# A change to a kernel

A Trainium2 kernel in Tile. Each change is traced through the code before it is run; then its result is given, and at the end why.

## The inputs

From the reference program:

~~~python
D_MODEL = 1024
BATCH = 1
SEQ = 256
DEPTH = 1
CHUNK = 64
Q_BLOCK = 128
ATT_WIDTH = D_MODEL // 2
ATT_HEAD_DIM = 64
ATT_HEADS = ATT_WIDTH // (2 * ATT_HEAD_DIM)
LRU_WIDTH = D_MODEL - ATT_WIDTH
LRU_BLOCKS = 8
LRU_BLOCK_DIM = LRU_WIDTH // LRU_BLOCKS
LRU_C = 8.0
CONV_WIDTH = 4
IN_COLS = 3 * ATT_WIDTH + 2 * LRU_WIDTH
N_EXPERTS = 32
TOP_K = 4
D_EXPERT = D_MODEL
SWIGLU_LIMIT = 7.0
SWIGLU_ALPHA = 1.702
EXPERT_BLOCK = 256
ALPHA = (2.0 * DEPTH) ** 0.25
BETA = (8.0 * DEPTH) ** -0.25
LN_EPS = 1e-5
SUBLN_EPS = 1e-5
kernel_name = "hybrid_diffattn_rglru_moe_deepnorm"
~~~

The reference program's inputs, by name, type and shape:

~~~text
x: float32 [1, 256, 1024]
ln0_g: float32 [1024]
ln0_b: float32 [1024]
w_in: float32 [1, 1024, 2560]
conv_w: float32 [1, 4, 512]
conv_b: float32 [1, 512]
w_rg_a: float32 [1, 8, 64, 64]
b_rg_a: float32 [1, 8, 64]
w_rg_x: float32 [1, 8, 64, 64]
b_rg_x: float32 [1, 8, 64]
lru_lambda: float32 [1, 512]
lam_q1: float32 [1, 64]
lam_k1: float32 [1, 64]
lam_q2: float32 [1, 64]
lam_k2: float32 [1, 64]
subln_g: float32 [1, 128]
w_out: float32 [1, 1024, 1024]
ln1_g: float32 [1, 1024]
ln1_b: float32 [1, 1024]
w_router: float32 [1, 1024, 32]
b_router: float32 [1, 32]
w_gu: float32 [1, 32, 1024, 2048]
b_gu: float32 [1, 32, 2048]
w_down: float32 [1, 32, 1024, 1024]
b_down: float32 [1, 32, 1024]
ln2_g: float32 [1, 1024]
ln2_b: float32 [1, 1024]
~~~

## The kernel

This version passes the check below. Parts that the changes do not touch are left out, as marked.

~~~python
import math
from contextlib import ExitStack
import concourse.bass as bass
import concourse.tile as tile
from concourse import mybir
from concourse._compat import with_exitstack
from concourse.masks import make_identity
F32 = mybir.dt.float32
F32R = mybir.dt.float32r
I32 = mybir.dt.int32
AF = mybir.ActivationFunctionType
OP = mybir.AluOpType
AX = mybir.AxisListType
ENG = mybir.EngineType
P = 128
D = 1024
T = 256
NT = T // P
KT = D // P
H = 4
NE = 32
CAP = 64
OCAP = 32
ALPHA = 2.0 ** 0.25
EPS = 1e-5
LAM_INIT = 0.8 - 0.6 * math.exp(-0.0)
BIG = 1e30
BIGGEST = 3.4028234663852886e38
NW1 = 12
NW2 = 7
NW3 = 2
LATE = 13
NPRE = 7
SLOTS = (0, 0, 0, 0, 0, 0, 0, 3, 0, 1, 2, 4, 0, 0, 6, 0, 0, 7, 5, 8, 9)
NH = 12
NOF = (T - CAP) // OCAP
WARM = (9, 0, 2, 2)
SB = 4
LOP = ((0, 2, 3), (1, 3), (1, 3), (0, 1, 3), (0, 1, 2, 3), (0, 2), (1,))
RING = 1024
TKW = dict(schedule_with_timeline_sim=True)
GROUPS = [[e, e + 1] for e in range(0, NE, 2)]
@with_exitstack
def trunk(ctx, tc, x, ln0_g, ln0_b, w_in, conv_w, conv_b, w_rg_a, b_rg_a, w_rg_x, b_rg_x,
          lru_lambda, lam_q1, lam_k1, lam_q2, lam_k2, subln_g, w_out, ln1_g, ln1_b,
          w_router, b_router, w_gu, b_gu, w_down, b_down, ln2_g, ln2_b, out):
    nc = tc.nc
    ctx.enter_context(tc.manual_schedule(engines={ENG.PE, ENG.SP}))
    V, A, PE, G, SP = nc.vector, nc.scalar, nc.tensor, nc.gpsimd, nc.sync
    PSUM = bass.MemoryType.PSUM
    keep = ctx.enter_context(tc.tile_pool(name="keep", bufs=1))
    wpool = ctx.enter_context(tc.tile_pool(name="wpool", bufs=NW1, reuse_waits="tile"))
    sb, sa, sr = ExitStack(), ExitStack(), ExitStack()
    pb = sb.enter_context(tc.tile_pool(name="pb", bufs=1, side="right"))
    pr = sr.enter_context(tc.tile_pool(name="pr", bufs=1, side="right"))
    pa = sa.enter_context(tc.tile_pool(name="pa", bufs=1))
    s1p, s2p = ExitStack(), ExitStack()
    psp = s1p.enter_context(tc.tile_pool(name="psp", bufs=4, space=PSUM, side="right"))
    pss = s2p.enter_context(tc.tile_pool(name="pss", bufs=2, space=PSUM))
    wpool2 = []
    def f32(ap):
        return ap.bitcast(F32)
    def ps1(name):
        return psp.tile([P, 512], F32, tag="ps", name=name)
    def ps2(name):
        return pss.tile([P, 2, 512], F32, tag="sc", name=name)
    acc = [keep.tile([P, D], F32, name=f"acc{t}") for t in range(NT)]
    def kunit(t, name, shape=(P, D)):
        return keep.tile(list(shape), F32, tag=f"K{t}", name=name)
    def unit(tag, name, shape=(P, 4, T), dtype=F32):
        return pa.tile(list(shape), dtype, tag=tag, name=name)
    def wtile(name, pool=0):
        return (wpool, *wpool2)[pool].tile([P, 2048], F32, tag=f"w{pool}", name=name)
    def load_in(c, parts=1):
        src = w_in[0][:, c * 512:(c + 1) * 512].rearrange("(j p) n -> p j n", p=P)
        ws = []
        for h in range(2):
            w = wtile(f"win{c}_{h}").rearrange("p (j n) -> p j n", j=4)
            n = 4 // parts
            for i in range(0, 4, n):
                SP.dma_start(w[:, i:i + n], src[:, 4 * h + i:4 * h + i + n])
            ws.append(w)
        return ws
    def load_out(c):
        ws = []
        for h in range(2):
            w = wtile(f"wout{c}_{h}").rearrange("p (j n) -> p j n", j=2)
            o = c * 512 + h * 256
            SP.dma_start(w, w_out[0][o:o + 256, :].rearrange("(j p) n -> p j n", p=P))
            ws.append(w)
        return ws
    def in_pair(c, jp):
        return win[c][jp // 2][:, 2 * (jp % 2):2 * (jp % 2) + 2]
    tmps = [pa.tile([P, 2, T], F32, tag="s", bufs=SB, name=f"xn{k2}") for k2 in range(SB)]
# ... lines 95 to 101 left out
    distm = pa.tile([P, 384], F32, name="distm")
    lamt = pa.tile([1, 6, 64], F32, name="lamt")
    lamr, lam2 = lamt[:, 0:4], lamt[:, 4:6]
    rows_d = pa.tile([16, P], F32, tag="rows", name="rows_d")
    rows_c = pa.tile([32, P], F32, tag="rows", name="rows_c")
    rows_1 = keep.tile([16, P], F32, name="rows_1")
    row_s = pa.tile([1, P], F32, name="row_s")
    xf = x.rearrange("b (t p) d -> p (b t) d", p=P)
    xt = [kunit(t, f"x{t}") for t in range(NT)]
    for t in range(NT):
        for n in range(2):
            SP.dma_start(xt[t][:, n * 512:(n + 1) * 512], xf[:, t, n * 512:(n + 1) * 512])
    for i, r in enumerate((ln0_g, ln0_b)):
        SP.dma_start(rows_d[8 * i:8 * i + 8, :], r.rearrange("(k c) -> k c", c=P))
    win, wout = {}, {}
    win[0] = load_in(0, 2)
    win[1] = load_in(1)
    for i, l in enumerate((lam_q1, lam_k1, lam_q2, lam_k2)):
        SP.dma_start(lamr[:, i, :], l)
    win[3] = load_in(3)
    SP.dma_start(rows_c[0:16, :], conv_w[0].rearrange("w (b c) -> (w b) c", c=P))
    SP.dma_start(rows_c[16:20, :], conv_b.rearrange("o (b c) -> (o b) c", c=P))
    SP.dma_start(rows_c[20:24, :], b_rg_a[0].rearrange("(b two) d -> b (two d)", two=2))
    SP.dma_start(rows_c[24:28, :], b_rg_x[0].rearrange("(b two) d -> b (two d)", two=2))
    SP.dma_start(rows_c[28:32, :], lru_lambda.rearrange("o (b c) -> (o b) c", c=P))
    G.memset(wg, 0.0)
    for i, w in enumerate((w_rg_a, w_rg_x)):
        s = w[0].rearrange("(b two) c d -> two c b d", two=2)
        for g in range(2):
            SP.dma_start(wg[g * 64:(g + 1) * 64, i, :, g * 64:(g + 1) * 64], s[g])
    for i, r in enumerate((ln1_g, ln1_b)):
        SP.dma_start(rows_1[8 * i:8 * i + 8, :], r[0].rearrange("(k c) -> k c", c=P))
    SP.dma_start(row_s, subln_g)
    win[2] = load_in(2)
    win[4] = load_in(4)
    wout[0] = load_out(0)
    wr = pb.tile([P, KT, NE], F32, name="wr")
    SP.dma_start(wr, w_router[0].rearrange("(j p) e -> p j e", p=P))
    br = pb.tile([1, NE], F32, name="br")
    SP.dma_start(br, b_router)
    bgu = pa.tile([P, 512], F32, tag="atto", name="bgu")
    bgs = [keep.tile([P, 512], F32R, name=f"bgu{i}") for i in range(2)]
    for q in range(4):
        SP.dma_start(bgu[q * 32:(q + 1) * 32, :], b_gu[0][:, q * 512:(q + 1) * 512])
    wout[1] = load_out(1)
    nchunk = [0]
    W = {}
    seq = [(e, h) for e in range(NE - 2) for h in range(NH)]
    seq += [(NE - 2 + i // KT, i % KT) for i in range(2 * KT)]
    seq += [(e, h) for e in (NE - 2, NE - 1) for h in range(KT, NH)]
    seq.insert(LATE * NH + KT, (LATE, NH))
    def load_chunk():
        i = nchunk[0]
        nchunk[0] += 1
        if i >= len(seq):
            return
        e, h = seq[i]
        w = wtile(f"we{e}_{h}", SLOTS[i % len(SLOTS)])
        if h < KT:
            SP.dma_start(w, w_gu[0, e][h * P:(h + 1) * P, :])
        elif h == NH:
            SP.dma_start(w[:NE, :D], b_down[0])
        else:
            w = w.rearrange("p (g n) -> p g n", g=2)
            s = w_down[0, e].rearrange("(g k p) n -> p g k n", g=2, p=P)[:, :, h - KT]
            for g in (slice(0, 1), slice(1, 2)) if i >= len(seq) - 2 else (slice(0, 2),):
                SP.dma_start(w[:, g], s[:, g])
        W[e, h] = w
    def w_dn(e, k, c0, n):
        return W[e, KT + k % 4][:, k // 4, c0:c0 + n]
    for _ in range(NPRE):
        load_chunk()
    ident = keep.tile([P, P], F32, name="ident")
    make_identity(nc, ident)
    warm = keep.tile([P, 1], F32, name="warm")
    eps_t = keep.tile([P, 1], F32, name="eps_t")
    V.memset(eps_t, EPS)
    zero_t = keep.tile([P, 1], F32, name="zero_t")
    V.memset(zero_t, 0.0)
    A.activation(warm, eps_t, AF.Sqrt)
    ones = keep.tile([P, P], F32, name="ones")
    G.memset(ones, 1.0)
    G.iota(distm[:, 0:128], pattern=[[-1, 128]], base=0, channel_multiplier=1,
           allow_small_or_imprecise_dtypes=True)
    G.iota(distm[:, 128:384], pattern=[[-1, 256]], base=128, channel_multiplier=1,
           allow_small_or_imprecise_dtypes=True)
    before = pb.tile([P, P], F32, name="before")
    G.memset(before, 1.0)
    G.affine_select(out=before, in_=before, pattern=[[1, P]], compare_op=OP.is_gt, fill=0.0,
                    base=0, channel_multiplier=-1)
    iota2 = keep.tile([P, 2, CAP], F32, name="iota2")
    G.iota(iota2, pattern=[[0, 2], [1, CAP]], base=1, channel_multiplier=0,
           allow_small_or_imprecise_dtypes=True)
    sq = {}
    def ln_var(st, name, pool):
        mv = pool.tile([P, 2], F32, tag="mv", bufs=2, name=f"mv_{name}")
        V.bn_aggr(mv, st)
        rs = pool.tile([P, 1], F32, tag="rs", bufs=2, name=f"rs_{name}")
        sq[name] = A.activation(rs, mv[:, 1:2], AF.Sqrt, bias=eps_t, scale=1.0)
        return mv, rs
    def ln_finish(st, name, pool):
        mv, rs = ln_var(st, name, pool)
        V.reciprocal(rs, rs)
        return mv, rs
    def split(hi, src, lo, eng=None, act=True):
        if act:
            A.activation(hi, src, AF.Copy)
        else:
            V.tensor_copy(hi, src)
        return (eng or V).tensor_sub(lo, src, f32(hi))
    def bcast_row(ps, rows, j, start=True, stop=True):
        PE.matmul(ps, ident[:16, j:j + 1].to_broadcast([16, P]), rows, start=start, stop=stop, skip_group_check=True)
    def small_transpose(dst, src, ps, rows):
        PE.matmul(ps[:, :rows], src, ident[:rows, :rows], start=True, stop=True)
        V.tensor_copy(dst, ps[:, :rows])
    def pieces(name):
        return [pr.tile([P, 1024], F32R, tag=tag, bufs=n, name=f"{tag}{name}") for tag, n in (("hi", 4), ("lo", 3))]
    halves = {}
    def f32hi(c, jp):
        halves[c, jp] = [t.rearrange("p (j n) -> p j n", j=2) for t in pieces(f"{c}_{jp}")]
        return halves[c, jp][0]
    def split_lo(c, jp):
        hi, lo = halves[c, jp]
        (G if jp in LOP[c] else V).tensor_sub(lo, in_pair(c, jp), f32(hi))
    def split_in(c):
        last = None
        for jp in range(4):
            hi, lo = [t.rearrange("p (j n) -> p j n", j=2) for t in pieces(f"{c}_{jp}")]
            i = split(hi, in_pair(c, jp), lo, G if jp in LOP[c] else V)
            halves[c, jp] = hi, lo
            if jp not in LOP[c]:
                last = i
        return last
    def split_out(c):
        for j in range(4):
            if (c, j) == (1, 3):
                hi = pr.tile([P, 1024], F32R, tag="hi", bufs=4, name="hio1_3")
                lo = keep.tile([P, D], F32R, tag="K1", name="loo1_3")
            else:
                hi, lo = pieces(f"o{c}_{j}")
            split(hi, wout[c][j // 2][:, j % 2], lo, G if j in LOP[5 + c] else V)
            halves[5 + c, j] = hi, lo
    lps = [ps2(f"lnb{i}") for i in range(2)]
    wps = [lps[1][:, i] for i in range(2)]
    def busy(n, ps=None):
        for i in range(n):
            PE.matmul(wps[0][:, :P] if ps is None else ps, ident, ident, start=True, stop=True)
    busy(WARM[0])
    gb = pa.tile([P, 2, KT], F32, name="gb")
    hold = pr.tile([P, 1024], F32R, tag="hi", bufs=4, name="hold")
    V.memset(f32(hold[:, 0:1]), 0.0)
    xh = pr.tile([P, KT, T], F32R, tag="xh", name="xh")
    pst = [psp.tile([P, 2, T], F32, tag="ps", name=f"xT{k2}") for k2 in range(4)]
    st0 = [pa.tile([P, 2, 6], F32, tag="st", bufs=2, name=f"st0_{t}") for t in range(NT)]
    def stats(t, h):
        V.bn_stats(st0[t][:, h], xt[t][:, h * 512:(h + 1) * 512])
    def rows_n(t, mv, rs):
        V.tensor_scalar(xt[t], xt[t], mv[:, 0:1], rs, op0=OP.subtract, op1=OP.mult)
        for k in range(KT):
            PE.transpose(pst[k // 2][:, k % 2, t * P:(t + 1) * P], xt[t][:, k * P:(k + 1) * P], ident)
    def lnb_rows(i, ks):
        for k in ks:
            bcast_row(lps[i][:, k // 4, k % 4 * P:(k % 4 + 1) * P], rows_d, i * KT + k, k % 4 == 0)
# ... lines 265 to 277 left out
    def rest(k2):
        sl = slice(2 * k2, 2 * k2 + 2)
        return V.tensor_sub(xo[:, sl], tmps[k2], f32(xh[:, sl]))
# ... lines 281 to 313 left out
    def passes(c, jp, j, k, m):
        hi, lo = halves[c, jp]
        ms = slice(m * P, (m + 1) * P)
        return (hi[:, j, ms], xh[:, k]), (hi[:, j, ms], xo[:, k]), (lo[:, j, ms], xh[:, k])
    def proj(c, ps, ks, ms=(0, 1, 2, 3)):
        for k in ks:
            for m in ms:
                for i, (a, b) in enumerate(passes(c, k // 2, k % 2, k, m)):
                    PE.matmul(ps[m // 2][:, m % 2], a, b, start=k == 0 and m % 2 == 0 and i == 0,
                              stop=k == KT - 1 and i == 2, skip_group_check=True)
    def pj(c):
        return [psp.tile([P, 2, T], F32, tag="ps", name=f"pj{c}_{h}") for h in range(2)]
# ... lines 326 to 328 left out
    ps = pj(0)
# ... lines 330 to 333 left out
    ps = pj(1)
# ... lines 335 to 343 left out
    lams = pa.tile([1, 2], F32, name="lams")
    lam1 = pa.tile([1, 1], F32, name="lam1")
    lam = pa.tile([P, 1], F32, name="lam")
    with tc.issue_after(ln_xo.ins):
        V.tensor_mul(lam2, lamr[:, 0::2, :], lamr[:, 1::2, :])
    V.tensor_reduce(lams, lam2, axis=AX.X, op=OP.add)
    A.activation(lams, lams, AF.Exp)
    V.tensor_sub(lam1, lams[:, 0:1], lams[:, 1:2])
    V.tensor_scalar(lam1, lam1, LAM_INIT, None, op0=OP.add)
    ps = ps2("ps_lam")[:, 0]
# ... lines 354 to 360 left out
    def scores(h):
# ... lines 362 to 367 left out
        s = pa.tile([P, 2, 384], F32, tag="s", bufs=SB, name=f"s{h}")
# ... lines 369 to 371 left out
        mx = pa.tile([P, 2, 2], F32, tag="mx", bufs=2, name=f"mx{h}")
        zs = pa.tile([P, 2, 2], F32, tag="zs", bufs=2, name=f"zs{h}")
# ... lines 374 to 392 left out
    pc = pa.tile([P, 8, 4], F32, name="pc")
# ... lines 394 to 406 left out
    csp = pa.tile([P, 4], F32, name="csp")
    e1 = pa.tile([P, 4], F32, name="e1")
    s1 = pa.tile([P, 4], F32, name="s1")
    z1 = pa.tile([P, 4], F32, name="z1")
    h1 = pa.tile([P, 4], F32, name="h1")
    ncsp = pa.tile([P, 4], F32, name="ncsp")
# ... lines 413 to 430 left out
    def values(ks):
        for k in ks:
            hi, lo = halves[2, k // 2]
            for t in range(NT):
                ts = slice(t * P, (t + 1) * P)
                for i, (a, b) in enumerate(((xh[:, k, ts], hi[:, k % 2]), (xo[:, k, ts], hi[:, k % 2]),
                                            (xh[:, k, ts], lo[:, k % 2]))):
                    PE.matmul(vps[t], a, b, start=k == 0 and i == 0, stop=k == KT - 1 and i == 2)
    def weights_t(h):
        ps = ps1(f"aT{h}")
        for i in range(3):
            PE.transpose(ps[:, i * P:(i + 1) * P], sm[h][:, 0, i * P:(i + 1) * P], ident)
        A.activation(sm[h][:, 1], ps[:, :384], AF.Copy)
# ... lines 444 to 452 left out
    for which, dst, bi in ((0, r_t, 5), (1, i_t, 6)):
        for h in range(2):
            ps = psp.tile([P, 2, T], F32, tag="ps", name=f"gate{which}_{h}")
# ... lines 456 to 474 left out
    V.scalar_tensor_tensor(th, a2, 1.0, th, op0=OP.add, op1=OP.mult)
# ... lines 476 to 478 left out
    gsub = pa.tile([P, 1], F32, name="gsub")
    gb1 = keep.tile([P, 2, KT], F32, name="gb1")
    ps = ps1("gb1_ps")
# ... lines 482 to 484 left out
    on = unit("U2", "on", (P, NT, H, P))
    ms = pa.tile([P, NT, H], F32, name="ms")
# ... lines 487 to 504 left out
    wrg = pb.tile([P, KT, NE], F32, name="wrg")
    wrb = pb.tile([P, KT, NE], F32, name="wrb")
    wsum = pb.tile([P, 2, NE], F32, name="wsum")
    cwb = pb.tile([P, 2, NE], F32, name="cwb")
# ... lines 509 to 512 left out
    atth = pa.tile([P, 4, T], F32R, tag="atth", name="atth")
    atto = pa.tile([P, 4, T], F32R, tag="atto", name="atto")
    for hh in range(2):
        atp = ps2(f"atp{hh}")[:, 0].rearrange("p (h t) -> p h t", h=2)
        for h in range(2):
            for qt in range(NT):
                PE.transpose(atp[:, h, qt * P:(qt + 1) * P], on[:, qt, 2 * hh + h], ident)
        hs = slice(2 * hh, 2 * hh + 2)
        A.activation(atth[:, hs], atp, AF.Identity, bias=zero_t, scale=gsub)
        att_lo = V.scalar_tensor_tensor(atto[:, hs], atp, gsub, f32(atth[:, hs]), op0=OP.mult, op1=OP.subtract)
# ... lines 523 to 533 left out
    with tc.issue_after(msq.ins):
        for h in range(2):
            hs = slice(2 * h, 2 * h + 2)
            A.activation(gl[:, hs], gps[h], AF.Gelu_apprx_tanh)
            V.tensor_mul(rec[:, hs], rec[:, hs], gl[:, hs])
            split(rech[:, hs], rec[:, hs], reco[:, hs])
    split_out(1)
    ps = ps2("cw_ps")[:, 0]
    PE.matmul(ps[:, :2 * NE], ones, wsum, start=True, stop=False, skip_group_check=True)
    PE.matmul(ps[:, NE:2 * NE], ones[0:1, :], br, start=False, stop=True, skip_group_check=True)
    V.tensor_copy(cwb, ps[:, :2 * NE].rearrange("p (a b) -> p a b", a=2))
    mix = [[ps1(f"mix{t}_{n}") for n in range(2)] for t in range(NT)]
    def out_mm(t, n, h, o, hl, first, last):
        ts, ns = slice(t * P, (t + 1) * P), slice(n * 512, (n + 1) * 512)
        for i, (a, b) in enumerate(((h[:, ts], hl[0][:, ns]), (o[:, ts], hl[0][:, ns]), (h[:, ts], hl[1][:, ns]))):
            PE.matmul(mix[t][n], a, b, start=first and i == 0, stop=last and i == 2)
    for j in range(4):
        for t in range(NT):
            for n in range(2):
                out_mm(t, n, atth[:, j], atto[:, j], halves[5, j], j == 0, False)
    def out_rec(t, n, js=range(4)):
        for j in js:
            out_mm(t, n, rech[:, j], reco[:, j], halves[6, j], False, j == 3)
    pgu, begun = [], {}
    def open_pgu():
        pgu.append(ctx.enter_context(tc.tile_pool(name="pgu", bufs=3, space=PSUM, reuse_waits="tile")))
    def begin_gu(e, w=CAP, bs=None):
        n = 2 * D * w // P
        ps = begun.pop(e, {}) if w == CAP else {}
        for b in range(n // 512) if bs is None else bs:
            if b in ps:
                continue
            ps[b] = pgu[0].tile([P, 512], F32, tag="gu", name=f"h{e}_{b}") if w == CAP else mc(f"h{e}")
            ng = P // w
            pick = keep.tile([P, ng, w], F32R, tag="pick", bufs=2, name=f"pick{e}_{b}")
            A.activation(pick, ident.rearrange("p (g c) -> p g c", g=ng)[:, :, 32 * b + e:32 * b + e + 1]
                         .to_broadcast([P, ng, w]), AF.Copy)
            for i in range(2):
                PE.matmul(ps[b], pick.rearrange("p g w -> p (g w)"), bgs[i], start=i == 0, stop=False,
                          skip_group_check=True)
        if w == CAP:
            begun[e] = ps
        return ps
    n1 = [kunit(t, f"n1_{t}") for t in range(NT)]
    rT = pr.tile([P, KT, T], F32, tag="xh", name="rT")
    sel = keep.tile([P, NT, NE], F32, name="sel")
    gate = keep.tile([P, NT, NE], F32, name="gate")
    posm = keep.tile([P, NT, NE], F32, name="posm")
    st1 = [pb.tile([P, 2, 6], F32, tag="st", bufs=2, name=f"st1_{t}") for t in range(NT)]
    def residual(t, n):
        ns = slice(n * 512, (n + 1) * 512)
        V.scalar_tensor_tensor(acc[t][:, ns], acc[t][:, ns], ALPHA, mix[t][n], op0=OP.mult, op1=OP.add)
        V.bn_stats(st1[t][:, n], acc[t][:, ns])
    def rows_t(t, n):
        ps = ps2(f"rT{t}_{n}")[:, 0] if t == 0 else ps1(f"rT{t}_{n}")
        for j in range(4):
            k = n * 4 + j
            PE.transpose(ps[:, j * P:(j + 1) * P], acc[t][:, k * P:(k + 1) * P], ident)
        return A.activation(rT[:, n * 4:n * 4 + 4, t * P:(t + 1) * P], ps.rearrange("p (j n) -> p j n", j=4), AF.Copy)
    def logits(t, ps, ks=range(KT)):
        for k in ks:
            PE.matmul(ps, rT[:, k, t * P:(t + 1) * P], wrg[:, k], start=k == 0, stop=k == KT - 1)
    def small(tag, t, n):
        return pb.tile([P, n], F32, tag=tag, bufs=2, name=f"{tag}{t}")
    L, rem = [], []
    def top4(t, ps, mv, rs):
        nm, lb = small("nm", t, 1), small("lb", t, NE)
        m, z = small("m8", t, 8), small("z", t, NE + 4)
        l, r = keep.tile([P, NE + 4], F32, name=f"L{t}"), keep.tile([P, 2], F32, name=f"rem{t}")
        L.append(l), rem.append(r)
        V.memset(l[:, NE:], -BIGGEST)
        V.tensor_scalar(nm, mv[:, 0:1], rs, -1.0, op0=OP.mult, op1=OP.mult)
# ... lines 606 to 609 left out
        V.max(m, l[:, :NE])
        V.tensor_scalar(r[:, 0:1], m[:, 0:1], -1.0, None, op0=OP.mult)
        V.memset(m[:, 4:8], -BIGGEST)
        V.match_replace(z, m, l, -BIGGEST)
        return V.tensor_tensor(sel[:, t], z[:, :NE], l[:, :NE], op=OP.not_equal)
    def normal(t, mv, rs, nm=None):
        if nm is None:
            V.tensor_scalar(n1[t], acc[t], mv[:, 0:1], rs, op0=OP.subtract, op1=OP.mult)
        else:
            A.activation(n1[t], acc[t], AF.Identity, bias=nm, scale=rs)
        G.memset(acc[t], 0.0)
# ... lines 621 to 635 left out
    rows_t(1, 0)
    s2p.close()
    open_pgu()
    begin_gu(0, CAP, (0,))
    evac = rows_t(1, 1)
    lg.append(ps1("lg1")[:, :NE])
    logits(1, lg[1])
    begin_gu(0, CAP, (1,))
    top4(0, lg[0], mv0, rs0)
    normal(0, mv0, rs0)
    pos = [ps1(f"pos{t}")[:, :NE] for t in range(NT)]
    cps = ps1("cnt_ps")
    PE.matmul(pos[0], before, sel[:, 0], start=True, stop=True)
    PE.matmul(pos[1], ones, sel[:, 0], start=True, stop=False)
    busy(WARM[2], cps[:, P:2 * P])
    top4(1, lg[1], mv1, rs1)
    PE.matmul(pos[1], before, sel[:, 1], start=False, stop=True)
    for t in range(NT):
        PE.matmul(cps[0:1, :NE], ones[:, 0:1], sel[:, t], start=t == 0, stop=t == NT - 1)
    for t in range(NT):
        placed = V.scalar_tensor_tensor(posm[:, t], pos[t], 1.0, sel[:, t], op0=OP.add, op1=OP.mult)
    begin_gu(1, CAP, (0,))
    busy(WARM[3], cps[:, P:2 * P])
    cnt = keep.tile([1, NE], I32, name="cnt")
    cpad = keep.tile([1, NE + 1], F32, name="cpad")
    cmax = keep.tile([1, NE], I32, name="cmax")
    V.memset(cpad, 0.0)
    sa.close()
    for i in range(NW2):
        wpool2.append(ctx.enter_context(tc.tile_pool(name=f"wpool{i + 2}", bufs=1, reuse_waits="tile")))
    for _ in range(NW1 - NPRE + NW2 - 1):
        load_chunk()
    s1p.close()
    sr.close()
    sb.close()
    loop = ExitStack()
    for i in range(NW3):
        wpool2.append(ctx.enter_context(tc.tile_pool(name=f"wpool{i + 2 + NW2}", bufs=1, reuse_waits="tile")))
    for _ in range(NW3 + 1):
        load_chunk()
    wk = loop.enter_context(tc.tile_pool(name="wk", bufs=2, side="right", reuse_waits="tile"))
    pdn = loop.enter_context(tc.tile_pool(name="pdn", bufs=1, space=PSUM, reuse_waits="tile", side="right"))
    pmc = loop.enter_context(tc.tile_pool(name="pmc", bufs=3, space=PSUM, reuse_waits="tile", side="right"))
    def mc(name):
        return pmc.tile([P, 512], F32, tag="mc", name=name)
    hot = []
    def gather(es, width, pm, eng, tag):
        n = len(es) * width
        S = wk.tile([P, NT, n], F32, tag=f"S{tag}", bufs=1, name=f"S{es[0]}")
        for t in range(NT):
            for i in range(len(es)):
                last = eng.tensor_scalar(S[:, t, i * width:(i + 1) * width], iota2[:, 0, 0:width], pm[:, t, i:i + 1],
                                         None, op0=OP.is_equal)
        hot.append(last)
        return S, [], tag
    def gather_mm(S, xg, tag, half):
        n = S.shape[-1]
        xg.append(wk.tile([P, 4, n], F32, tag=f"xg{tag}", bufs=2 if tag == "o" else 3, name=f"xg{half}"))
        ps = mc("xg_ps")
        ks = range(half * 4, half * 4 + 4)
        for k in ks:
            for t in range(NT):
                PE.matmul(ps[:, (k % 4) * n:(k % 4 + 1) * n], n1[t][:, k * P:(k + 1) * P], S[:, t],
                          start=t == 0, stop=t == NT - 1)
        for k in ks:
            o, s = xg[half][:, k % 4], ps[:, (k % 4) * n:(k % 4 + 1) * n]
            g, b = gb1[:, 0, k:k + 1], gb1[:, 1, k:k + 1]
            if half:
                V.tensor_scalar(o, s, g, b, op0=OP.mult, op1=OP.add)
            else:
                A.activation(o, s, AF.Identity, bias=b, scale=g)
    def gu_mm(e, xg, o, w, mid=None):
        ng = P // w
        n = 2 * D // ng
        ps = begin_gu(e, w)
        if w == CAP:
            begun.pop(e)
        nb = n // 512
        order = [(k, b) for k in range(KT - 2) for b in range(nb)]
        order += [(k, b) for b in range(nb) for k in range(KT - 2, KT)]
        for i, (k, b) in enumerate(order):
            if i == 3 * nb and mid:
                mid()
            for g in range(ng):
                c0 = g * n + b * 512
                PE.matmul(ps[b][g * w:(g + 1) * w], xg[k // 4][:, k % 4, o:o + w],
                          W[e, k][:, c0:c0 + 512],
                          start=False, stop=k == KT - 1, skip_group_check=True)
        return ps
    def swiglu(e, ps, b, g):
        ns = slice(b * 256, (b + 1) * 256)
        l = wk.tile([P, 256], F32, tag="l", name=f"l{e}")
        s = wk.tile([P, 256], F32, tag="sg", name=f"sg{e}")
        V.tensor_scalar(g[:, ns], ps[b][:, 0::2], 7.0, None, op0=OP.min)
        A.activation(s, g[:, ns], AF.Sigmoid, scale=1.702)
        V.tensor_scalar(l, ps[b][:, 1::2], 7.0, -7.0, op0=OP.min, op1=OP.max)
        V.scalar_tensor_tensor(l, l, 1.0, g[:, ns], op0=OP.add, op1=OP.mult)
        V.tensor_mul(g[:, ns], l, s)
    def act_t(e, g, b, at):
        ps = mc(f"actT_ps{e}")
        for c in range(2):
            PE.transpose(ps[:, c * P:(c + 1) * P], g[:, (2 * b + c) * P:(2 * b + c + 1) * P], ident)
        A.activation(at, ps[:, :2 * P].rearrange("p (c n) -> p c n", c=2), AF.Copy)
    def gtile(e):
        return wk.tile([P, 512], F32, tag="g", bufs=1, name=f"g{e}")
    def down_mm(e, at, ps):
        for k in (0, 4, 1, 5, 2, 6, 3, 7):
            for n in range(2):
                gs = slice((n + e) % 2 * CAP, (n + e) % 2 * CAP + CAP)
                PE.matmul(ps[n][gs], at[:, k % 4, k // 4 * CAP:(k // 4 + 1) * CAP], w_dn(e, k, n * 512, 512),
                          start=k == 0, stop=k == KT - 1, skip_group_check=True)
    def dtiles(e):
        return [pdn.tile([P, 512], F32, tag=f"dn{n}", name=f"y{e}_{n}") for n in range(2)]
    def ytile(e, n):
        return wk.tile([P, 512], F32, tag=f"y{n}", bufs=1, name=f"ysb{e}_{n}")
    def gate_rows(e):
        sg = wk.tile([P, NT, 3 * CAP], F32, tag="sgate", bufs=1, name=f"sgate{e}")
        for i in range(3):
            for t in range(NT):
                o = e + i % 2
                G.tensor_scalar(sg[:, t, i * CAP:(i + 1) * CAP], iota2[:, 0], posm[:, t, o:o + 1],
                                gate[:, t, o:o + 1], op0=OP.is_equal, op1=OP.mult)
        return sg
    def gate_t(e, sg):
        ps = mc(f"gt_ps{e}").rearrange("p (n t) -> p n t", n=2)
        for n in range(2):
            for t in range(NT):
                PE.transpose(ps[:, n, t * P:(t + 1) * P], sg[:, t, n * CAP:n * CAP + P], ident)
        gt = wk.tile([P, 2, T], F32, tag="gtT", bufs=1, name=f"gtT{e}")
        A.activation(gt, ps, AF.Copy)
        return gt
    def combine(t, n, y, gt, pp):
        PE.matmul(pp, gt[:, n, t * P:(t + 1) * P], y, start=True, stop=True)
        ns = slice(n * 512, (n + 1) * 512)
        V.tensor_add(acc[t][:, ns], acc[t][:, ns], pp)
    def shifted(e, i):
        pm = wk.tile([P, NT, 1], F32, tag="pm", name=f"pm{e}_{i}")
        V.tensor_scalar(pm, posm[:, :, e:e + 1], -float(CAP + i * OCAP), None, op0=OP.add)
        return pm
    def more_up(e, i, aof):
        xg = gather([e], OCAP, shifted(e, i), V, "o")
        for half in range(2):
            gather_mm(*xg, half)
        g = gtile(e) if e < NE - 1 else wk.tile([P, 512], F32, tag="xgg", bufs=3, name=f"go{e}")
        swiglu(e, gu_mm(e, xg[1], 0, OCAP), 0, g)
        act_t(e, g, 0, aof[:, i])
    def more_down(e, i, aof):
        pm = shifted(e, i)
        ng, n = P // OCAP, 256
        sg = wk.tile([P, NT, P], F32, tag="l", name=f"sgateo{e}")
        for t in range(NT):
            for g in range(ng):
                V.tensor_scalar(sg[:, t, g * OCAP:(g + 1) * OCAP], iota2[:, 0, 0:OCAP], pm[:, t, 0:1],
                                gate[:, t, e:e + 1], op0=OP.is_equal, op1=OP.mult)
        ps = mc(f"gto_ps{e}")
        for t in range(NT):
            PE.transpose(ps[:, t * P:(t + 1) * P], sg[:, t], ident)
        gt = wk.tile([P, T], F32, tag="sg", name=f"gtTo{e}")
        A.activation(gt, ps[:, :T], AF.Copy)
        ps = mc(f"yo{e}")
        for k in range(KT):
            for g in range(ng):
                PE.matmul(ps[g * OCAP:(g + 1) * OCAP, :n], aof[:, i, k % 2, k // 2 * OCAP:(k // 2 + 1) * OCAP],
                          w_dn(e, k, g * n, n), start=k == 0, stop=k == KT - 1, skip_group_check=True)
        y = wk.tile([P, n], F32, tag="l", name=f"yo{e}")
        A.activation(y, ps[:, :n], AF.Copy)
        for t in range(NT):
            for g in range(ng):
                gs, ns = slice(g * OCAP, (g + 1) * OCAP), slice(g * n, (g + 1) * n)
                pp = mc(f"cbo{e}_{t}_{g}")
                PE.matmul(pp[:, :n], gt[gs, t * P:(t + 1) * P], y[gs, :], start=True, stop=True)
                V.tensor_add(acc[t][:, ns], acc[t][:, ns], pp[:, :n])
    def levels(cv, f, e, aof):
        with tc.If(cv > CAP, preferred_fallthrough_block=False):
            f(e, 0, aof)
            with tc.If(cv > CAP + OCAP, preferred_fallthrough_block=False):
                f(e, 1, aof)
                f(e, 2, aof)
                with tc.If(cv > CAP + 3 * OCAP, preferred_fallthrough_block=False):
                    for i in range(3, NOF):
                        f(e, i, aof)
    def value(ap):
        return nc.values_load(ap, engines=[ENG.PE, ENG.DVE, ENG.Activation], min_val=0, max_val=T)
    aof = wk.tile([P, NOF, 2, P], F32, bufs=1, name="aof")
    def overflow(e):
        with tc.If(value(cmax[0:1, e:e + 1]) > CAP, preferred_fallthrough_block=False):
            if e > 0:
                levels(value(cnt[0:1, e - 1:e]), more_down, e - 1, aof)
            levels(value(cnt[0:1, e:e + 1]), more_up, e, aof)
            if e == NE - 1:
                levels(value(cnt[0:1, e:e + 1]), more_down, e, aof)
    where = {e: (i, j) for i, g in enumerate(GROUPS) for j, e in enumerate(g)}
    xgs = {}
    def need(i, eng, half):
        if i < len(GROUPS):
            es = GROUPS[i]
            if i not in xgs:
                xgs[i] = gather(es, CAP, posm[:, :, es[0]:es[-1] + 1], eng, "g")
            gather_mm(*xgs[i], half)
    def start_acc(n):
        ns = slice(n * 512, (n + 1) * 512)
        gT = wk.tile([NE, T], F32, tag="l", name=f"gT{n}")
        rows = wk.tile([16, P], F32, tag="sg", name=f"rows{n}")
        G.tensor_scalar(rows, rows_1, ALPHA, None, op0=OP.mult)
        ps = mc(f"gT{n}")
        for t in range(NT):
            PE.transpose(ps[:NE, t * P:(t + 1) * P], gate[:, t], ident)
        V.tensor_copy(gT, ps[:NE, :T])
        pg = mc(f"g1_{n}")
        for k in range(4):
            bcast_row(pg[:, k * P:(k + 1) * P], rows, 4 * n + k, k == 0)
        for t in range(NT):
            tmp = gtile(f"x{n}_{t}")
            ab = mc(f"ab{n}_{t}")
            V.tensor_mul(tmp, n1[t][:, ns], pg)
            PE.matmul(ab, gT[:, t * P:(t + 1) * P], W[LATE, NH][:NE, ns], start=True, stop=False, skip_group_check=True)
            for k in range(4):
                bcast_row(ab[:, k * P:(k + 1) * P], rows, KT + 4 * n + k, False)
            V.tensor_add(tmp, tmp, ab)
            V.tensor_add(acc[t][:, ns], acc[t][:, ns], tmp)
    need(0, V, 0)
    S0 = hot[0]
    V.tensor_copy(cnt, cps[0:1, :NE])
    V.tensor_copy(cpad[:, 1:NE + 1], cps[0:1, :NE])
    V.tensor_tensor(cmax, cpad[:, 0:NE], cpad[:, 1:NE + 1], op=OP.max)
    with tc.issue_after(evac.ins), tc.issue_after(sq["ln1_1"].ins), tc.issue_after(S0.ins):
        for t in range(NT):
            A.activation(L[t], L[t], AF.Exp, bias=rem[t][:, 0:1], scale=1.0)
            V.tensor_mul(L[t][:, :NE], L[t][:, :NE], sel[:, t])
            V.tensor_reduce(rem[t][:, 1:2], L[t][:, :NE], axis=AX.X, op=OP.add)
            V.reciprocal(rem[t][:, 1:2], rem[t][:, 1:2])
            V.tensor_scalar(gate[:, t], L[t][:, :NE], rem[t][:, 1:2], None, op0=OP.mult)
    def ahead(e, h):
        while nchunk[0] < min(len(seq), NH * e + h + (e > LATE or (e == LATE and h == NH)) + len(SLOTS)):
            load_chunk()
    def first(e):
        gi, gj = where[e]
        ps = gu_mm(e, xgs[gi][1], gj * CAP, CAP, None if e else lambda: need(0, V, 1))
        ahead(e, KT)
        g = gtile(e)
        for b in range(2):
            swiglu(e, ps, b, g)
        return g
    def turned(e, g, tag="actT", bufs=1):
        at = wk.tile([P, 4, P], F32, tag=tag, bufs=bufs, name=f"actT{e}")
        for b in range(2):
            act_t(e, g, b, at[:, 2 * b:2 * b + 2])
        return at
    def finish(t):
        if pend:
            for n in range(2):
                combine(t, n, pend[0][n], pend[1], mc(f"cb{e}_{n}"))
    pend = None
    overflow(0)
    for e in range(NE - 1):
        if e > 1:
            overflow(e)
        g = first(e)
        finish(e % 2)
        if e % 2 == 0:
            sg = gate_rows(e)
        else:
            gt = gate_t(e, sg)
        need(where[e][0] + 1, G, where[e][1])
        at = turned(e, g)
        if e == LATE:
            for n in range(2):
                start_acc(n)
        if e % 2 == 0:
            ps = dtiles(e)
        if e < NE - 2:
            if e == 0:
                overflow(1)
            down_mm(e, at, ps)
            ahead(e, NH)
        if e % 2:
            pend = [ytile(e, n) for n in range(2)], gt
            for n in range(2):
                A.activation(pend[0][n], ps[n], AF.Copy)
    e = NE - 1
    g = first(e)
    overflow(e)
    fps = [[mc(f"fin{t}_{n}") if (t, n) == (1, 1) else
            pgu[0].tile([P, 512], F32, tag="gu", name=f"fin{t}_{n}") for n in range(2)] for t in range(NT)]
    for t in range(NT):
        for n in range(2):
            PE.matmul(fps[t][n], ident, acc[t][:, n * 512:(n + 1) * 512], start=True, stop=False)
            if t == 1:
                PE.matmul(fps[t][n], pend[1][:, n, P:], pend[0][n], start=False, stop=False)
    gt = gate_t(e, sg)
    at2 = turned(e, g, "xgg", 3)
    down_mm(e - 1, at, ps)
    lnc = [kunit(i, n) for i, n in enumerate(("g2b", "b2b"))]
    for i, row in enumerate((ln2_g, ln2_b)):
        SP.dma_start(lnc[i], row.to_broadcast([P, D]))
    down_mm(e, at2, ps)
    of = out.rearrange("b (t p) d -> p (b t) d", p=P)
    y = [ytile(e, n) for n in range(2)]
    st2 = [wk.tile([P, 2, 6], F32, tag="st2", name=f"st2_{t}") for t in range(NT)]
    def scaled_rows(t, n):
        ns = slice(n * 512, (n + 1) * 512)
        mv, rs = ln2[t]
        V.scalar_tensor_tensor(acc[t][:, ns], fps[t][n], mv[:, 0:1], lnc[0][:, ns], op0=OP.subtract, op1=OP.mult)
        V.scalar_tensor_tensor(acc[t][:, ns], acc[t][:, ns], rs, lnc[1][:, ns], op0=OP.mult, op1=OP.add)
    with tc.manual_schedule(engines={ENG.DVE, ENG.Activation}):
        A.activation(warm, eps_t, AF.Sqrt)
        A.activation(y[0], ps[0], AF.Copy)
        V.tensor_copy(y[1], ps[1])
        for t in range(NT):
            for n in range(2):
                PE.matmul(fps[t][n], gt[:, n, t * P:(t + 1) * P], y[n], start=False, stop=True)
        ln2 = []
        for t in range(NT):
            for n in range(2):
                V.bn_stats(st2[t][:, n], fps[t][n])
                if (t, n) == (1, 0):
                    V.reciprocal(ln2[0][1], ln2[0][1])
            ln2.append(ln_var(st2[t], f"ln2_{t}", wk))
        ns = slice(512, 1024)
        mv, rs = ln2[1]
        nm = wk.tile([P, 1], F32, bufs=1, name="nm")
        a = acc[1][:, ns]
        V.scalar_tensor_tensor(acc[0][:, :512], fps[0][0], ln2[0][0][:, 0:1], lnc[0][:, :512],
                               op0=OP.subtract, op1=OP.mult)
        V.reciprocal(rs, rs)
        V.tensor_scalar(nm, mv[:, 0:1], rs, -1.0, op0=OP.mult, op1=OP.mult)
        A.activation(a, fps[1][1], AF.Identity, bias=nm, scale=rs)
        G.tensor_mul(a, a, lnc[0][:, ns])
        G.tensor_add(a, a, lnc[1][:, ns])
        V.scalar_tensor_tensor(acc[0][:, :512], acc[0][:, :512], ln2[0][1], lnc[1][:, :512], op0=OP.mult, op1=OP.add)
        scaled_rows(0, 1)
        scaled_rows(1, 0)
    for t, n in ((0, 0), (0, 1), (1, 0), (1, 1)):
        ns = slice(n * 512, (n + 1) * 512)
        SP.dma_start(of[:, t, ns], acc[t][:, ns])
    loop.close()
_INS = ['x', 'ln0_g', 'ln0_b', 'w_in', 'conv_w', 'conv_b', 'w_rg_a', 'b_rg_a', 'w_rg_x', 'b_rg_x',
        'lru_lambda', 'lam_q1', 'lam_k1', 'lam_q2', 'lam_k2', 'subln_g', 'w_out', 'ln1_g', 'ln1_b',
        'w_router', 'b_router', 'w_gu', 'b_gu', 'w_down', 'b_down', 'ln2_g', 'ln2_b']
_OUTS = [((1, 256, 1024), 'float32')]
def kernel(**inputs):
# ... lines 977 to 980 left out
    from concourse.bass_utils import run_bass_kernel_spmd as _run
    nc = _bacc.Bacc("TRN2", target_bir_lowering=False, num_devices=1, dynamic_dma_scratch_size=RING)
    arrays, args = {}, []
    for name in _INS:
        a = _np.ascontiguousarray(inputs[name])
        arrays[f"in_{name}_dram"] = a
        args.append(nc.dram_tensor(f"in_{name}_dram", a.shape, _mybir.dt.from_np(a.dtype), kind="ExternalInput").ap())
    for i, (shape, dtype) in enumerate(_OUTS):
        dt = _mybir.dt.from_np(_np.dtype(dtype))
        args.append(nc.dram_tensor(f"out_{i}_dram", shape, dt, kind="ExternalOutput").ap())
# ... lines 991 to 995 left out
~~~

## The check

Each version is built for the chip and then run in the instruction-level simulator with its race detector on. The run must end, and the outputs must be finite and agree with the reference within bounds. A version can fail by a data race, a semaphore race, a deadlock, NaN or inf, wrong values, a read of memory that it has not written, or a refusal by the build. The simulator fills memory that was never written with NaN and refuses most reads of bytes that still belong to an earlier tile. Tile gives a tile its slot at its first write; tiles of one tag take their slots in the order in which the code first writes them, while other ready work may be reordered; a deadlock over slots is found when the kernel is built.

## Change 1, to the kernel above

~~~diff
--- before.py
+++ after.py
@@ -34,6 +34,7 @@
 SLOTS = (0, 0, 0, 0, 0, 0, 0, 3, 0, 1, 2, 4, 0, 0, 6, 0, 0, 7, 5, 8, 9)
 NH = 12
 NOF = (T - CAP) // OCAP
+FIN = (10, 12)
 WARM = (9, 0, 2, 2)
 SB = 4
 LOP = ((0, 2, 3), (1, 3), (1, 3), (0, 1, 3), (0, 1, 2, 3), (0, 2), (1,))
@@ -145,7 +146,7 @@
         SP.dma_start(bgu[q * 32:(q + 1) * 32, :], b_gu[0][:, q * 512:(q + 1) * 512])
     wout[1] = load_out(1)
     nchunk = [0]
-    W = {}
+    W, late = {}, []
     seq = [(e, h) for e in range(NE - 2) for h in range(NH)]
     seq += [(NE - 2 + i // KT, i % KT) for i in range(2 * KT)]
     seq += [(e, h) for e in (NE - 2, NE - 1) for h in range(KT, NH)]
@@ -153,8 +154,6 @@
     def load_chunk():
         i = nchunk[0]
         nchunk[0] += 1
-        if i >= len(seq):
-            return
         e, h = seq[i]
         w = wtile(f"we{e}_{h}", SLOTS[i % len(SLOTS)])
         if h < KT:
@@ -164,9 +163,16 @@
         else:
             w = w.rearrange("p (g n) -> p g n", g=2)
             s = w_down[0, e].rearrange("(g k p) n -> p g k n", g=2, p=P)[:, :, h - KT]
-            for g in (slice(0, 1), slice(1, 2)) if i >= len(seq) - 2 else (slice(0, 2),):
-                SP.dma_start(w[:, g], s[:, g])
+            if i >= len(seq) - 2:
+                late.append((w, s))
+            else:
+                SP.dma_start(w, s)
         W[e, h] = w
+        if len(late) == 2:
+            for n, parts in ((0, (2, 2)), (1, (2, 1))):
+                for (w, s), step in zip(late, parts):
+                    for g in range(0, 2, step):
+                        SP.dma_start(w[:, g:g + step, n * 512:(n + 1) * 512], s[:, g:g + step, n * 512:(n + 1) * 512])
     def w_dn(e, k, c0, n):
         return W[e, KT + k % 4][:, k // 4, c0:c0 + n]
     for _ in range(NPRE):
@@ -555,15 +561,16 @@
         for j in js:
             out_mm(t, n, rech[:, j], reco[:, j], halves[6, j], False, j == 3)
     pgu, begun = [], {}
+    sgu, smc = ExitStack(), ExitStack()
     def open_pgu():
-        pgu.append(ctx.enter_context(tc.tile_pool(name="pgu", bufs=3, space=PSUM, reuse_waits="tile")))
+        pgu.append(sgu.enter_context(tc.tile_pool(name="pgu", bufs=3, space=PSUM, reuse_waits="tile")))
     def begin_gu(e, w=CAP, bs=None):
         n = 2 * D * w // P
         ps = begun.pop(e, {}) if w == CAP else {}
         for b in range(n // 512) if bs is None else bs:
             if b in ps:
                 continue
-            ps[b] = pgu[0].tile([P, 512], F32, tag="gu", name=f"h{e}_{b}") if w == CAP else mc(f"h{e}")
+            ps[b] = pgu[-1].tile([P, 512], F32, tag="gu", name=f"h{e}_{b}") if w == CAP else mc(f"h{e}")
             ng = P // w
             pick = keep.tile([P, ng, w], F32R, tag="pick", bufs=2, name=f"pick{e}_{b}")
             A.activation(pick, ident.rearrange("p (g c) -> p g c", g=ng)[:, :, 32 * b + e:32 * b + e + 1]
@@ -675,9 +682,9 @@
         load_chunk()
     wk = loop.enter_context(tc.tile_pool(name="wk", bufs=2, side="right", reuse_waits="tile"))
     pdn = loop.enter_context(tc.tile_pool(name="pdn", bufs=1, space=PSUM, reuse_waits="tile", side="right"))
-    pmc = loop.enter_context(tc.tile_pool(name="pmc", bufs=3, space=PSUM, reuse_waits="tile", side="right"))
+    pmc = [smc.enter_context(tc.tile_pool(name="pmc", bufs=3, space=PSUM, reuse_waits="tile", side="right"))]
     def mc(name):
-        return pmc.tile([P, 512], F32, tag="mc", name=name)
+        return pmc[-1].tile([P, 512], F32, tag="gu", name=name)
     hot = []
     def gather(es, width, pm, eng, tag):
         n = len(es) * width
@@ -714,8 +721,8 @@
         order = [(k, b) for k in range(KT - 2) for b in range(nb)]
         order += [(k, b) for b in range(nb) for k in range(KT - 2, KT)]
         for i, (k, b) in enumerate(order):
-            if i == 3 * nb and mid:
-                mid()
+            if mid:
+                mid(i)
             for g in range(ng):
                 c0 = g * n + b * 512
                 PE.matmul(ps[b][g * w:(g + 1) * w], xg[k // 4][:, k % 4, o:o + w],
@@ -738,12 +745,14 @@
         A.activation(at, ps[:, :2 * P].rearrange("p (c n) -> p c n", c=2), AF.Copy)
     def gtile(e):
         return wk.tile([P, 512], F32, tag="g", bufs=1, name=f"g{e}")
-    def down_mm(e, at, ps):
-        for k in (0, 4, 1, 5, 2, 6, 3, 7):
+    def down_part(e, at, ps, k, n):
+        gs = slice((n + e) % 2 * CAP, (n + e) % 2 * CAP + CAP)
+        PE.matmul(ps[n][gs], at[:, k % 4, k // 4 * CAP:(k // 4 + 1) * CAP], w_dn(e, k, n * 512, 512),
+                  start=k == 0, stop=k == KT - 1, skip_group_check=True)
+    def down_mm(e, at, ps, j):
+        for k in (j, j + 4):
             for n in range(2):
-                gs = slice((n + e) % 2 * CAP, (n + e) % 2 * CAP + CAP)
-                PE.matmul(ps[n][gs], at[:, k % 4, k // 4 * CAP:(k // 4 + 1) * CAP], w_dn(e, k, n * 512, 512),
-                          start=k == 0, stop=k == KT - 1, skip_group_check=True)
+                down_part(e, at, ps, k, n)
     def dtiles(e):
         return [pdn.tile([P, 512], F32, tag=f"dn{n}", name=f"y{e}_{n}") for n in range(2)]
     def ytile(e, n):
@@ -819,11 +828,16 @@
     aof = wk.tile([P, NOF, 2, P], F32, bufs=1, name="aof")
     def overflow(e):
         with tc.If(value(cmax[0:1, e:e + 1]) > CAP, preferred_fallthrough_block=False):
+            if e == NE - 1:
+                for t in range(NT):
+                    V.memset(acc[t], 0.0)
             if e > 0:
                 levels(value(cnt[0:1, e - 1:e]), more_down, e - 1, aof)
             levels(value(cnt[0:1, e:e + 1]), more_up, e, aof)
             if e == NE - 1:
                 levels(value(cnt[0:1, e:e + 1]), more_down, e, aof)
+                for t in range(NT):
+                    fin(t, ident, acc[t])
     where = {e: (i, j) for i, g in enumerate(GROUPS) for j, e in enumerate(g)}
     xgs = {}
     def need(i, eng, half):
@@ -868,9 +882,9 @@
     def ahead(e, h):
         while nchunk[0] < min(len(seq), NH * e + h + (e > LATE or (e == LATE and h == NH)) + len(SLOTS)):
             load_chunk()
-    def first(e):
+    def first(e, mid=None):
         gi, gj = where[e]
-        ps = gu_mm(e, xgs[gi][1], gj * CAP, CAP, None if e else lambda: need(0, V, 1))
+        ps = gu_mm(e, xgs[gi][1], gj * CAP, CAP, mid)
         ahead(e, KT)
         g = gtile(e)
         for b in range(2):
@@ -890,7 +904,7 @@
     for e in range(NE - 1):
         if e > 1:
             overflow(e)
-        g = first(e)
+        g = first(e, None if e else lambda i: i == 6 and need(0, V, 1))
         finish(e % 2)
         if e % 2 == 0:
             sg = gate_rows(e)
@@ -906,29 +920,45 @@
         if e < NE - 2:
             if e == 0:
                 overflow(1)
-            down_mm(e, at, ps)
+            for j in range(4):
+                down_mm(e, at, ps, j)
             ahead(e, NH)
         if e % 2:
             pend = [ytile(e, n) for n in range(2)], gt
             for n in range(2):
                 A.activation(pend[0][n], ps[n], AF.Copy)
+    smc.close()
+    sgu.close()
+    pgu.append(loop.enter_context(tc.tile_pool(name="pend", bufs=2, space=PSUM, reuse_waits="tile")))
+    pmc.append(pgu[-1])
+    pfin = loop.enter_context(tc.tile_pool(name="pfin", bufs=1, space=PSUM, reuse_waits="tile"))
+    fps = [[pfin.tile([P, 512], F32, tag=f"fin{t}_{n}", name=f"fin{t}_{n}") for n in range(2)] for t in range(NT)]
+    def fin(t, a, b, ns=range(2), start=False, stop=False):
+        for n in ns:
+            PE.matmul(fps[t][n], a if a is ident else a[:, n, t * P:(t + 1) * P],
+                      b[n] if a is not ident else b[:, n * 512:(n + 1) * 512],
+                      start=start, stop=stop, skip_group_check=True)
+    todo = [lambda t=t, n=n: fin(t, ident, acc[t], (n,), True) for t in range(NT) for n in range(2)]
+    todo += [lambda n=n: fin(1, pend[1], pend[0], (n,)) for n in range(2)]
     e = NE - 1
-    g = first(e)
-    overflow(e)
-    fps = [[mc(f"fin{t}_{n}") if (t, n) == (1, 1) else
-            pgu[0].tile([P, 512], F32, tag="gu", name=f"fin{t}_{n}") for n in range(2)] for t in range(NT)]
-    for t in range(NT):
-        for n in range(2):
-            PE.matmul(fps[t][n], ident, acc[t][:, n * 512:(n + 1) * 512], start=True, stop=False)
-            if t == 1:
-                PE.matmul(fps[t][n], pend[1][:, n, P:], pend[0][n], start=False, stop=False)
+    g = first(e, lambda i: i in FIN and todo.pop(0)())
+    down_mm(e - 1, at, ps, 0)
+    todo.pop(0)()
     gt = gate_t(e, sg)
     at2 = turned(e, g, "xgg", 3)
-    down_mm(e - 1, at, ps)
+    for j in range(1, 4):
+        down_mm(e - 1, at, ps, j)
+        if todo:
+            todo.pop(0)()
+    overflow(e)
     lnc = [kunit(i, n) for i, n in enumerate(("g2b", "b2b"))]
     for i, row in enumerate((ln2_g, ln2_b)):
         SP.dma_start(lnc[i], row.to_broadcast([P, D]))
-    down_mm(e, at2, ps)
+    down_mm(e, at2, ps, 0)
+    down_mm(e, at2, ps, 1)
+    for n in range(2):
+        for k in (2, 6, 3, 7):
+            down_part(e, at2, ps, k, n)
     of = out.rearrange("b (t p) d -> p (b t) d", p=P)
     y = [ytile(e, n) for n in range(2)]
     st2 = [wk.tile([P, 2, 6], F32, tag="st2", name=f"st2_{t}") for t in range(NT)]
@@ -942,8 +972,7 @@
         A.activation(y[0], ps[0], AF.Copy)
         V.tensor_copy(y[1], ps[1])
         for t in range(NT):
-            for n in range(2):
-                PE.matmul(fps[t][n], gt[:, n, t * P:(t + 1) * P], y[n], start=False, stop=True)
+            fin(t, gt, y, stop=True)
         ln2 = []
         for t in range(NT):
             for n in range(2):
~~~

### Trace

**Step 1. Hunks in order.**
- `FIN = (10, 12)`: trip numbers inside `gu_mm`.
- `late` list; `load_chunk` loses its bound; the last two chunks' DMAs become five column-split DMAs on SP.
- `sgu`, `smc` stacks own `pgu` and `pmc`; `begin_gu` uses `pgu[-1]`; `mc` uses `pmc[-1]` under tag "gu".
- `gu_mm` calls `mid(i)` on every trip.
- `down_part`/`down_mm(e, at, ps, j)` split the k loop.
- `overflow(31)` zeroes `acc`, and adds `acc` into `fps` at its end.
- `first(e, mid)`; the loop passes `need(0, V, 1)` at trip 6.
- After the loop: `pmc` and `pgu` close, `pend` (2 banks) and `pfin` (4 banks) open, `fin`, `todo`, a new order for the tail, `overflow(31)` moved later.
- The final gated matmuls go through `fin`.

**Step 2. Can `seq[i]` overrun?** `seq` has 360 + 16 + 8 + 1 = 385 entries. The direct calls are 7, then 12-7+7-1 = 11, then 3: 21 in all. Every other call sits under `while nchunk[0] < min(len(seq), ...)`, so i never exceeds 384. The `len(late) == 2` test is likewise true on the last call only, so nothing is loaded twice.

**Step 3. The last two chunks.** i = 383 is (31,10), i = 384 is (31,11). 383 % 21 = 5 and 384 % 21 = 6, both slot class 0. `SLOTS` has twelve zeros and `NW1` is 12, so these tiles follow chunks 362 and 363, which are (30,1) and (30,2). Their readers are in `gu_mm(30)`, issued before `ahead(30, KT)`, whose limit 360+8+1+21 = 390 brings all 385 in. First writes come in order: the pair is walked as `late[0]`, `late[1]` for n = 0. Coverage: n = 0 steps 2 and 2, n = 1 steps 2 and 1; both groups and all 1024 columns of each tile are written. `W[e, h] = w` runs before the loop rebinds `w`. The readers in `down_part(31, ...)` and `more_down(31)` come later in the code.

**Step 4. PSUM pools.** Old: `pgu` 3 left, `pdn` 2 and `pmc` 3 right, with `pmc` opened after `pdn`. So `smc.close()` takes the top of the right side, and `sgu.close()` the only left pool. New: 2 + 4 + 2 = 8 banks, exactly the eight that the Trainium skill's PSUM page gives. Is a tile of a closed pool still used? `begun` is popped in each `gu_mm` with width CAP, and only e = 0 and 1 are begun early. Loop trip 30 has `need(16, ...)`, which does nothing; its `mc` tiles from `finish` and `turned` are evacuated by lines already written. Nothing outlives the close.

**Step 5. `mid`.** For e = 0, trip 6 is k = 3, b = 0; half 1 is first read at k = 4, trip 8. For width OCAP `mid` is None. For e = 31 trips 10 and 12 pop `fin00` and `fin01`. These write `pfin` banks, not the open `ps[b]` banks, so the start flag clears no bits of another group.

**Step 6. `todo` count and sums.** Six entries: `fin00`, `fin01`, `fin10`, `fin11`, pend n=0, pend n=1. Two pops in `first`, one after `down_mm(30, 0)`, three in j = 1..3: all gone before `overflow(31)`. Each `fps` bank starts with `start=True` over 128 partitions × 512 columns. `acc[0]` already holds expert pair 28/29, since `finish(0)` ran at e = 30; `fin(1, pend[1], pend[0])` adds it for t = 1, slice `t * P` = 128 onward. Nothing is counted twice.

**Step 7. Overflow after `fps` has taken `acc`.** `V.memset(acc[t], 0.0)` follows the `ident` reads in code, a write-after-read that Tile tracks. Only the extra rows are then summed, and `fin(t, ident, acc[t])` adds them with `start=False`. If the branch is skipped, `fps` is already complete. Engines used are PE, DVE and Activation, those of `value`. `aof` still holds expert 30 when `more_down(30)` runs, ahead of `more_up(31)`. `n1` is still whole: `lnc` is written after `overflow`.

**Step 8. Slot "gtT", `bufs=1`.** Does `gate_t(31)` now meet a live `pend[1]`? Yes: its transposes precede, on PE, the two matmuls that read the old `gt`. `A.activation(gt, ps)` must therefore wait until after `down_mm(30, 3)` and the last `todo`. Does PE wait for that copy first? Its `ps` tile holds one "gu" slot of two. `act_t` b=0 takes the other, freed by `swiglu` b=1; its copy into `at2` frees it; `act_t` b=1 takes it again. None of these needs the `gt` copy, provided ACT may run the `at2` copies first. `manual_schedule` there names PE and SP only, so ACT's ready work can pass the blocked copy. All of it lies between `overflow(30)` and `overflow(31)`, with no branch between. PE then goes on to the pend reads, the slot frees, `gt` is written. No cycle.

**Step 9. Is a slot taken by strict rotation?** Rotation would give `act_t` b=1 the slot held by `gate_t`, and would close a cycle. Slots come from a free pool. The old tail shows it as well: `mc(f"fin1_1")` stayed live to the end while `gate_t` and two `act_t` tiles passed through 3 slots; the fourth tile in rotation would have hit `fin1_1`. So a freed slot serves.

**Step 10. Tag "xgg", 3 slots.** `at2` now stays live over `overflow(31)`, where up to six `go31` tiles are written. `xg` of group 15 is last read in `gu_mm(31)`, so two slots are free, and each `go31` dies at its `act_t`. Inside the branch, "gu" tiles are each evacuated before the next pair is needed, so two slots suffice.

**Step 11. Down split.** For e = 31 the order is k = 0, 4, 1, 5 on both n, then 2, 6, 3, 7 per n: k = 0 first, k = 7 last. Experts 30 and 31 write opposite 64-partition halves of each bank, (n+e)%2, which are separate quadrants; the PSUM page clears bits per bank and written quadrant. `at` (tag "actT") is untouched, as `at2` uses "xgg". The `y` tiles wait for the pend reads, already issued.

**Step 12. Weighing.** The omitted lines, including parts of `scores` and `top4`, are not altered. The riskiest new access is the `gt` copy that waits for matmuls issued behind its own transposes; it closes because ACT is outside the outer `manual_schedule` and `act_t` can reuse its own freed slot. No fault was found on any traced path, so the forecast is a pass, with a build-time slot deadlock as the leading alternative.

Verdict before the run: it passes the check (chance of passing: 85 in 100).

### Result

The version deadlocked.

~~~text
DeadlockException: Deadlock detected!
Tile g2b_37432 (needed by I-37434, InstDMACopy from kernel.py::956) is waiting for a slot of tag 'K0' of pool 'keep' (bufs=1); all of that tag's slots are held by n1_0_1213.
Tile go31_36502 (needed by I-35988, BassTileConditionalBlock from kernel.py::830) is waiting for a slot of tag 'xgg' of pool 'wk' (bufs=3); only 1 of that tag's slots is held (by actT31_35952), but this control-flow block can't start until as many are free as its body uses.
If the tiles on a line above must be live at the same time, raise bufs= for their tag or give some of them another tag.
  line 1020, in kernel: with _tile.TileContext(nc, **TKW) as tc:
~~~

## Trying a fix

Step 10 counts one `go31` slot at a time, but the message says that the block cannot start until as many "xgg" slots are free as its body uses. Of `bufs=3`, `actT31` holds one. `overflow(31)` contains six calls of `more_up`, each making a `go31`, likely enough for the block to claim all three slots. The moved `overflow(e)` now follows `turned(e, g, "xgg", 3)`, and `at2` is read only by the later `down_mm(e, at2, ...)`, issued behind the block. `n1_0` is read inside the block, so `g2b` waits for K0 as a consequence. A repair must take `go31` or `at2` off the shared tag. Expert 31 avoided `gtile` because `g31` was live there; after `turned` it is dead, so tag "g" serves without more SBUF.

~~~diff
--- before.py
+++ after.py
@@ -786,5 +786,5 @@
         for half in range(2):
             gather_mm(*xg, half)
-        g = gtile(e) if e < NE - 1 else wk.tile([P, 512], F32, tag="xgg", bufs=3, name=f"go{e}")
+        g = gtile(e)
         swiglu(e, gu_mm(e, xg[1], 0, OCAP), 0, g)
         act_t(e, g, 0, aof[:, i])
~~~

The block no longer asks for "xgg", so `at2` may stay live across it. Its "g" slot is freed by the transposes in `turned`, issued on PE before the branch, and earlier experts already run six `more_up` calls through one such slot. No space is added. The remaining risk is a second wait hidden by the first, above all the two "gu" slots of `pend`, but their tiles are evacuated before the block. A pass is likely. Chance of passing: 86 in 100.

The patched version passed the check.

The pass confirms that the slot cycle is gone. The message also settles the block's demand: with one of three slots held, two free ones were too few, and the first kernel passes with the same six calls and `bufs=3`, so the block asks for all three. The patch cures the fault for the check and was not run on a chip. "must take" is too strong: the message also offers more `bufs`, and `at2` could take another tag. "read only by the later `down_mm(e, at2, ...)`" omits the `down_part` loop.

## Why change 1 failed

The deciding rule comes from the message: a conditional block waits at its start until each tag has as many free slots as its whole body takes for the tiles it first writes. In the passing kernel `overflow(e)` ran before `turned`, with the `xg` tiles of the last group already read, so all of "xgg" could be free. In change 1 `at2` holds one of the three slots at the block's start, and its readers stand behind the block. The use comes to no more than the tag's three slots, though the body writes six `go31` tiles.

On a chip. The build stops while the instructions are being ordered, so no program exists and nothing reaches a chip.

The trace in hindsight. Step 10 says "so two slots are free, and each `go31` dies at its `act_t`". Both parts are true; the error was to take them as enough, as if slots inside the conditional were claimed one tile at a time, as in straight-line code. Its argument for the two "gu" slots has the same gap, though the patched version builds with them. The count to make was the body's use against the slots free at entry.

The printed line `g = gtile(e) if e < NE - 1 else wk.tile(...)` was the clue: its special case fits the old order, where `g31` was live and "xgg" could be free. The change reversed both conditions and left the line. The patched version drops the special case.

Step 12 ranked the "gtT" wait as the main risk; the message does not list that tag, and the patched version builds with that wait in place. Steps 2, 3 and 6 recount correctly.

To carry over. When a tile comes to be live across a conditional block, for instance because the block is moved past the tile's write, compare, for each tag its body writes, the slots free at entry with what the whole body uses, and recheck any tag chosen for the old order.
